# A change to a kernel

A Trainium2 kernel in raw Bass. Each change is traced through the code before it is run; then its result is given, and at the end why.

## The inputs

From the reference program:

~~~python
D_MODEL = 1024
BATCH = 1
SEQ = 512
DEPTH = 2
DEC_BATCH = 8
DEC_SEQ = 4
PAST_LEN = 2048
PAGE_SIZE = 128
N_A_LAYERS = DEPTH // 2
N_B_LAYERS = DEPTH - N_A_LAYERS
POOL_WINDOWS = (2, 4, 8, 16)
POOL_GROUPS = len(POOL_WINDOWS)
POOL_GROUP_DIM = D_MODEL // POOL_GROUPS
POOL_PAD = max(POOL_WINDOWS) - 1
DIL_PATTERNS = ((128, 1), (512, 4), (2048, 16))
N_DIL_GROUPS = len(DIL_PATTERNS)
HEAD_DIM = 64
HEADS_PER_GROUP = D_MODEL // 128
N_HEADS = N_DIL_GROUPS * HEADS_PER_GROUP
ATTN_GROUP_WIDTH = HEADS_PER_GROUP * HEAD_DIM
Q_WIDTH = N_DIL_GROUPS * ATTN_GROUP_WIDTH
KV_WIDTH = 2 * Q_WIDTH
N_BUCKETS = 32
MAX_DISTANCE = 2048
D_FF = ((8 * D_MODEL // 3 + 127) // 128) * 128
ALPHA = (2.0 * DEPTH) ** 0.25
BETA = (8.0 * DEPTH) ** -0.25
LN_EPS = 1e-5
Q_BLOCK = 128
NEG = -1e30
kernel_name = 'yoco_pool_dilated_macaron_deepnorm_step'
_drawn_inputs = setup_inputs
def setup_inputs(seed: int = 0) -> dict:
    key = jax.random.key(seed)
    ks = jax.random.split(key, 20)
    def nrm(k, shape, scale):
        return jax.random.normal(k, shape, jnp.float32) * scale
    x_prompt = nrm(ks[0], (BATCH, SEQ, D_MODEL), 1.0)
    x_sample = nrm(ks[1], (DEC_BATCH, DEC_SEQ, D_MODEL), 1.0)
    state_pool = nrm(ks[2], (N_A_LAYERS, DEC_BATCH, POOL_PAD, D_MODEL), 1.0)
    caches = [nrm(ks[3 + g], (DEC_BATCH, min(w, PAST_LEN), 2, HEADS_PER_GROUP, HEAD_DIM), 1.0)
              for g, (w, _) in enumerate(DIL_PATTERNS)]
    ln_g = 1.0 + nrm(ks[6], (DEPTH, 3, D_MODEL), 0.05)
    ln_b = nrm(ks[7], (DEPTH, 3, D_MODEL), 0.02)
    ffn_w13 = nrm(ks[8], (DEPTH, 2, D_MODEL, 2 * D_FF), D_MODEL ** -0.5)
    ffn_w2 = nrm(ks[9], (DEPTH, 2, D_FF, D_MODEL), (D_FF ** -0.5) * BETA)
    pool_w_in = nrm(ks[10], (N_A_LAYERS, D_MODEL, D_MODEL), D_MODEL ** -0.5)
    pool_w_grp = nrm(ks[11], (N_A_LAYERS, POOL_GROUPS, POOL_GROUP_DIM, POOL_GROUP_DIM), POOL_GROUP_DIM ** -0.5)
    pool_scale = 1.0 + nrm(ks[12], (N_A_LAYERS, D_MODEL), 0.1)
    pool_w_out = nrm(ks[13], (N_A_LAYERS, D_MODEL, D_MODEL), (D_MODEL ** -0.5) * BETA)
    kv_scale = jnp.array([1.0, BETA], jnp.float32)[None, None, :, None]
    attn_w_kv = (nrm(ks[14], (D_MODEL, N_DIL_GROUPS, 2, ATTN_GROUP_WIDTH), D_MODEL ** -0.5) * kv_scale).reshape(D_MODEL, KV_WIDTH)
    attn_w_q = nrm(ks[15], (N_B_LAYERS, D_MODEL, Q_WIDTH), D_MODEL ** -0.5)
    attn_w_o = nrm(ks[16], (N_B_LAYERS, ATTN_GROUP_WIDTH, D_MODEL), (ATTN_GROUP_WIDTH ** -0.5) * BETA)
    rel_bias = nrm(ks[17], (N_BUCKETS, N_HEADS), 0.3)
    return {'x_prompt': x_prompt, 'x_sample': x_sample, 'state_pool': state_pool,
            'cache_kv_w128': caches[0], 'cache_kv_w512': caches[1], 'cache_kv_w2048': caches[2],
            'ln_g': ln_g, 'ln_b': ln_b, 'ffn_w13': ffn_w13, 'ffn_w2': ffn_w2,
            'pool_w_in': pool_w_in, 'pool_w_grp': pool_w_grp, 'pool_scale': pool_scale, 'pool_w_out': pool_w_out,
            'attn_w_kv': attn_w_kv, 'attn_w_q': attn_w_q, 'attn_w_o': attn_w_o, 'rel_bias': rel_bias}
def setup_inputs(seed=0):
    import zlib
    import numpy as np
    out = dict(_drawn_inputs(seed))
    spreads = {}
    factors = {'cache_kv_w128': 3.27, 'cache_kv_w512': 3.046, 'cache_kv_w2048': 3.248, 'rel_bias': 6.792}
    for name, (base, spread) in spreads.items():
        noise = np.random.default_rng([zlib.crc32(name.encode()), seed]).standard_normal(out[name].shape)
        drawn = base * np.exp(spread * noise) if base else spread * noise
        out[name] = __import__('jax').numpy.asarray(drawn.astype(out[name].dtype))
    for name, factor in factors.items():
        out[name] = (out[name] * factor).astype(out[name].dtype)
    return out
~~~

## The kernel

This version passes the check below. Parts that the changes do not touch are left out, as marked.

~~~python
import math
from contextlib import ExitStack
import concourse.bass as bass
import numpy as np
from concourse import mybir
F32 = mybir.dt.float32
F32R = mybir.dt.float32r
ACT = mybir.ActivationFunctionType
ALU = mybir.AluOpType
AX_X = mybir.AxisListType.X
P = 128
D, SEQ, DEC_B, DEC_S = 1024, 512, 8, 4
SAMP = DEC_B * DEC_S
T = SEQ + SAMP
HALF = T // 2
DC = D // P
FF = 2816
FC = FF // P
KH = FC // 2
PAD = 15
DH = 64
HEADS = 8
GW = HEADS * DH
GC = GW // P
NG = 3
DIL = (1, 4, 16)
WIN = (128, 512, 2048)
NKEY = 129
NBUCKET, MAXDIST = 32, 2048
QB = SEQ // P
ALPHA = (2.0 * 2) ** 0.25
LN_EPS = 1e-5 / ALPHA ** 2
NEG = -1e30
RP = 384
SK = NG * (P + SAMP)
NCK = 9
BW = 16 + SAMP
PG, PB, PS = 0, 48, 96
NPAR = 104
STAGES = [("up0", 22, 8), ("down0", 8, 11), ("pin", 4, 8), ("pgrp", 1, 8), ("pout", 4, 8),
          ("up1", 22, 8), ("down1", 8, 11), ("up2", 22, 8), ("down2", 8, 11),
          ("q", 6, 8), ("kv", 12, 8), ("wo", 4, 4), ("up3", 22, 8), ("down3", 8, 11)]
EARLY = 3
ACCS = 2 * (DC - 1)
RES = ("down0", "pout", "down1", "down2", "wo", "down3")
UNITS = {n: u for n, u, _ in STAGES}
KT = {n: k for n, _, k in STAGES}
FIRST, AFTER = {}, {}
# ... lines 49 to 53 left out
def t5_bucket(dist):
    exact = NBUCKET // 2
    if dist < exact:
        return dist
    return min(exact + int(math.log(dist / exact) / math.log(MAXDIST / exact) * (NBUCKET - exact)), NBUCKET - 1)
# ... lines 59 to 91 left out
def first_turn(i):
    return isinstance(i, int) and i == 0
class Steps:
    def __init__(self, sem):
        self.sem, self.n, self.i, self.start = sem, 0, None, 0
    def add(self, instruction, k=1):
        instruction.then_inc(self.sem, k)
        self.n += k
    def value(self):
        if self.i is None:
            return self.n
        return self.start + self.per * self.i + (self.n - self.start)
    def turn(self, i, per):
        self.i, self.per, self.start = i, per, self.n
    def turns(self, count):
        assert self.n - self.start == self.per, (self.n - self.start, self.per)
        self.n, self.i = self.start + count * self.per, None
def build(nc, A, O):
    ctx = ExitStack()
    def sb(where, name, shape, dt=F32):
        return where.enter_context(nc.sbuf_tensor("t_" + name, shape, dt))
    def sem(name):
        return ctx.enter_context(nc.semaphore(name))
    with ctx:
        x = sb(ctx, "stream", [P, DC, T])
        rw = ExitStack()
        v_c = [sb(rw, f"cached_v{s}", [P, NCK - 1, GW]) for s in range(2)]
        rw.close()
        raw = [sb(ctx, f"w_raw{s}", [P, KH, P]) for s in range(2)]
        whi = [sb(ctx, f"w_hi{s}", [P, KH, P], F32R) for s in range(2)]
        wlo = [sb(ctx, f"w_lo{s}", [P, KH, P], F32R) for s in range(2)]
        ident = sb(ctx, "ident", [P, P])
        invd = sb(ctx, "inv_d", [P, P])
        par = sb(ctx, "params", [P, NPAR])
        eps = sb(ctx, "eps", [P, 1])
        root = sb(ctx, "root", [P, 1])
        rq = ExitStack()
        q_hi = sb(rq, "q_rows_hi", [SAMP, 2 * GW], F32R)
        sel = [sb(rq, "one_hot0", [SAMP, DEC_S, P], F32R)]
        rq.close()
        elem = sb(ctx, "elementwise", [P, 3 * T])
        sg, hf, sq = (elem[:, j * T:(j + 1) * T] for j in range(3))
        tab = sb(ctx, "bias_rows", [HEADS, NG, RP])
        s_bias = sb(ctx, "samp_bias", [P, NG * (P + BW)])
        s_sc = sb(rq, "samp_scores", [P, NG, 256])
        q_lo = sb(rq, "q_rows_lo", [SAMP, 2 * GW], F32R)
        sel += [sb(rq, "one_hot1", [SAMP, DEC_S, P], F32R)]
        rq.close()
        work = sb(ctx, "work", [P, 5 * T])
        accs, accq, mean, var, rstd = (work[:, j * T:(j + 1) * T] for j in range(5))
        s_row = work[:, 768:768 + 2 * SK].rearrange("p (k n) -> p k n", k=2)
        p_b = [work[:, n * NCK * 32:(n + 1) * NCK * 32].rearrange("p (t n) -> p t n", t=NCK) for n in range(2)]
        o_s = work[0:2 * 32, 768:768 + GW]
        s_stat = work[:, 1920:1928]
        s_nk = work[0:SAMP, 1928:1928 + NG * 256]
        p_key = elem[:, 0:NG * 256]
        p_nk = elem[0:SAMP, NG * 256:2 * NG * 256]
        hist = sb(ctx, "history", [P, DC, DEC_B * PAD])
        inv = sb(ctx, "inv_count", [P, 4, 16])
# ... lines 151 to 180 left out
        kvt = [sb(hq, f"kv_feat{s}", [P, T]) for s in range(2)]
# ... lines 182 to 204 left out
        kv_n = sb(rx, "kv_new", [SAMP, NG * 2 * GW])
# ... lines 206 to 216 left out
        ps = [ctx.enter_context(nc.psum_tensor(f"pair{j}", [P, 2, 512], F32)) for j in range(4)]
        pa, pb, pc, pd = ps
        def halves(t):
            return t[:, :, 0:HALF]
        def split(t):
            return t.rearrange("p (a n) -> p a n", a=2)
        kt_d = nc.dram_tensor("scratch_kt", [NG * GC, P, SEQ], F32)
        kv0_d = nc.dram_tensor("scratch_kv0", [SEQ, 2 * GW], F32)
        xs_d = nc.dram_tensor("scratch_x_parts", [2, P, DC * T], F32)
        tab_d = nc.dram_tensor("scratch_bias_rows", [NG, HEADS, P, RP], F32)
# ... lines 227 to 269 left out
        kv_t = [sem(f"kv_transposed{s}") for s in range(2)]
        kv_tok = [sem(f"kv_tok_ready{s}") for s in range(2)]
        kt_out = [sem(f"kt_stored{s}") for s in range(2)]
        kv_out = [sem(f"kv_stored{s}") for s in range(2)]
# ... lines 274 to 284 left out
        q_evac = sem("q_evac")
        kvn_out = sem("kv_new_stored")
        cached_in = [sem(f"cached_in{s}") for s in range(2)]
        value_in = [sem(f"value_in{s}") for s in range(2)]
        pb_zero = sem("samp_probs_zero")
        os_t = sem("samp_outputs_turned")
        qbd_ok = sem("q_blocks_ready")
        qb_ok = sem("q_blocks_b_ready")
        kc_t = sem("cached_keys_turned")
        kc_ok = sem("cached_keys_evacuated")
        kc_used = sem("cached_keys_used")
        qrow_t = sem("q_rows_turned")
        qhi_ok = sem("q_rows_hi")
        qlo_ok = sem("q_rows_lo")
        q_cast = sem("q_on_all_partitions")
        kq_used = sem("cached_keys_summed")
        kq_made = sem("cached_keys_times_q")
        snk_mm = sem("samp_new_scores")
        snk_ok = sem("samp_new_scores_evacuated")
        srow_t = sem("samp_rows_turned")
        srow_ok = sem("samp_rows_evacuated")
        smax_ok = sem("samp_max")
        sexp_ok = sem("samp_exp")
        snorm_ok = sem("samp_probs")
        pkey_t = sem("samp_probs_turned")
# ... lines 310 to 337 left out
        def rows(w):
            return w.rearrange("(k p) n -> p k n", p=P)
# ... lines 340 to 344 left out
        def unit_source(stage, s, i):
            if stage[:2] == "up":
                return w13[int(stage[2])][:, :, bass.ds(FF * s + i * P, P)]
            if stage[:4] == "down":
                return w2[int(stage[4])][:, KH * s:KH * (s + 1), bass.ds(i * P, P)]
            if stage == "pgrp":
                return w_grp[:, :, s * P:(s + 1) * P]
            w = {"pin": w_pin, "pout": w_pout, "kv": w_kv, "q": w_q, "wo": w_o}[stage]
            return w[:, :, bass.ds(2 * i * P + s * P, P)]
        block = ctx.enter_context(nc.Block())
        @block.sync
        def _(sp):
            def load(dst, src, s, k=16):
                sp.dma_start(dst, src).then_inc(s, k)
# ... lines 359 to 372 left out
            def stream(stage, i):
                for s in range(2):
                    if not (stage == "up0" and first_turn(i)):
                        sp.wait_ge(lo_made[s], FIRST[stage] + i)
                    sp.dma_start(raw[s][:, 0:KT[stage], :], unit_source(stage, s, i)).then_inc(raw_in[s], 16)
            def stream_all(stage, start=0):
                with sp.Fori(start, UNITS[stage]) as i:
                    stream(stage, i)
# ... lines 381 to 384 left out
            for g in range(NG):
                sp.dma_start(tab_d.ap()[g],
                             tab[:, g, :].unsqueeze(1).to_broadcast([HEADS, P, RP])).then_inc(tab_out, 16)
                stream("up0", 3 + g)
            sp.dma_start(O["pool_s"][0, :, 0:PAD - DEC_S, :], A["state_pool"][0, :, DEC_S:PAD, :]).then_inc(done, 16)
            stream_all("up0", 3 + NG)
            for stage in ("down0", "pin", "pgrp", "pout", "up1", "down1"):
# ... lines 392 to 395 left out
            for n, part in enumerate((xhi, xlo)):
                sp.dma_start(xs_d.ap()[n], part[:].rearrange("p c t -> p (c t)").bitcast(F32)).then_inc(xs_out, 16)
            stream_all("up2", 2)
            stream_all("down2")
# ... lines 400 to 402 left out
            for n, part in enumerate((yhi, ylo)):
                sp.dma_start(part[:].rearrange("p c t -> p (c t)").bitcast(F32), xs_d.ap()[n]).then_inc(xs_in, 16)
            stream_all("q", 1)
            def kt_store(i, s):
                g, j = i // 4, i % 4
                if j < 2:
                    sp.wait_ge(kv_evac[s], i + 1)
                    sp.dma_start(kt_d.ap()[g * GC + 2 * j + s], kvt[s][:, 0:SEQ]).then_inc(kt_out[s], 16)
            def kv_store(i, s):
                g, col = i // 4, ((i % 4) * 2 + s) * P
                sp.wait_ge(kv_tok[s], 2 * i + 2)
                if g == 0:
                    sp.dma_start(kv0_d.ap().rearrange("(j p) n -> p j n", p=P)[:, :, col:col + P],
# ... lines 416 to 423 left out
            def bias0(r, h, first=False):
                if not first:
                    sp.wait_ge(s_ok, HEADS * (r - 1) + 4 * h + 4)
                for c in range(QB):
                    k0 = P if c == 0 else 0
                    sp.dma_start(b0[32 * c:32 * c + 32, 4 * h:4 * h + 4, k0:256],
                                 bass.AP(tensor=tab_d, offset=4 * h * P * RP + P - 1 - r + k0,
                                         ap=[[RP - 4, 32], [P * RP, 4], [1, 256 - k0]])).then_inc(b0_in[h], 16)
# ... lines 432 to 451 left out
            for g in range(NG):
                sp.dma_start(O[f"kv_s{g}"].rearrange("b t k h d -> (b t) (k h d)"),
                             kv_n[:, g * 2 * GW:(g + 1) * 2 * GW]).then_inc(kvn_out, 16)
            for s in range(2):
                sp.wait_ge(w_used[s], FIRST["wo"])
# ... lines 457 to 489 left out
        def _(pe):
            def products(out, s, kt, hi, lo, first=True, last=True, each=None, at=0):
                for k in range(kt):
                    if each:
                        each(k)
                    for n, (w, a) in enumerate(((whi[s], hi), (whi[s], lo), (wlo[s], hi))):
                        for j in range(2):
                            m = nc.tensor.matmul(out[:, j, 0:HALF], w[:, at + k, :], a(k)[:, j * HALF:(j + 1) * HALF],
                                                 start=first and k == 0 and n == 0,
                                                 stop=last and k == kt - 1 and n == 2)
                return m
            def stream_x(k):
                return xhi[:, k, :]
            def stream_xl(k):
                return xlo[:, k, :]
# ... lines 505 to 519 left out
            for c in range(DC):
# ... lines 521 to 524 left out
                nc.tensor.transpose(ps[c % 2][:, 1, 0:SAMP], xtok[0:SAMP, 4, c * P:(c + 1) * P],
                                    ident[0:SAMP, 0:SAMP]).then_inc(in_t, 1)
            pe.wait_ge(ptok_in, 48)
            nc.tensor.transpose(pc[:, 0, 0:NPAR], ptok[:], ident[0:NPAR, 0:NPAR]).then_inc(par_t, 1)
            def up(stage, ready):
                f, base = int(stage[2]), FIRST[stage]
                def turn(i):
                    pe.wait_ge(lo_made[0], base + i + 1)
                    pe.wait_ge(gate_silu, FC * f + i)
                    products(pa, 0, DC, stream_x, stream_xl).then_inc(w_used[0], 1)
                    pe.wait_ge(lo_made[1], base + i + 1)
                    pe.wait_ge(h_made, FC * f + i)
                    products(pb, 1, DC, stream_x, stream_xl).then_inc(w_used[1], 1)
                first_units(stage, ready)
                with pe.Fori(1, FC) as i:
                    turn(i)
            def down(stage):
                f, base = int(stage[4]), FIRST[stage]
                def chunk(i, out, first=False):
                    for s in range(2):
                        pe.wait_ge(lo_made[s], base + i + 1)
                        if first:
                            pe.wait_ge(h_lo_made, FC * f + (KH if s == 0 else FC))
                        elif s == 0:
                            pe.wait_ge(res_made, DC * RES.index(stage) + i - 1)
                        products(out, s, KH, lambda k: hhi[:, KH * s + k, :], lambda k: hlo[:, KH * s + k, :],
                                 first=s == 0, last=s == 1).then_inc(w_used[s], 1)
# ... lines 552 to 558 left out
                def turn(i, first):
                    for s in range(2):
                        pe.wait_ge(lo_made[s], base + i + 1)
                        if not first:
                            evac(s, i)
                        products(ps[s], s, KT[stage], hi, lo, each=each if first and s == 0 else None) \
                            .then_inc(w_used[s], 1)
# ... lines 566 to 571 left out
            def norm(stage):
                n = RES.index(stage)
                def add(out, a, first):
                    for j in range(2):
                        m = nc.tensor.matmul(out[:, j, 0:HALF], invd[:], a[:, j * HALF:(j + 1) * HALF],
                                             start=first, stop=not first)
                    return m
# ... lines 579 to 581 left out
                pe.wait_ge(res_made, DC * (n + 1))
                add(pc, x[:, DC - 1, :], False).then_inc(stats, 1)
                pe.wait_ge(sq_made, DC * (n + 1))
                add(pd, sq, False).then_inc(stats, 1)
            pe.wait_ge(st_in, 16)
            for c in range(DC):
# ... lines 588 to 638 left out
            ready += DC
            linear("q", stream_x, stream_xl, lambda s, i: pe.wait_ge(q_evac, 2 * i - 1 + s), ready)
            def kv_units(s, i, first=False, each=None):
                pe.wait_ge(lo_made[s], FIRST["kv"] + i + 1)
                if not first:
                    pe.wait_ge(kv_evac[s], i)
                products(ps[s], s, DC, lambda k: yhi[:, k, :], lambda k: ylo[:, k, :], each=each) \
                    .then_inc(w_used[s], 1)
            def kv_transposes(s, i, first=False):
                pe.wait_ge(kv_evac[s], i + 1)
                if not first:
                    pe.wait_ge(kv_tok[s], 2 * i)
                for j in range(QB):
                    nc.tensor.transpose(ps[2 + s][:, 0, j * P:(j + 1) * P], kvt[s][:, j * P:(j + 1) * P], ident[:])
                nc.tensor.matmul(pc[SAMP * s:SAMP * (s + 1), 1, 0:P], kvt[s][:, SEQ:T], ident[:], start=True,
                                 stop=True).then_inc(kv_t[s], 1)
            def turn_keys(b, s):
                pe.wait_ge(cached_in[s], 24 * (b - s) + 48)
                if not first_turn(b):
                    pe.wait_ge(kq_made, (NCK - 1) * b)
                for c in range(GC):
                    m = nc.tensor.transpose(pd[:, 1, c * P:(c + 1) * P], cached[s][:, 0, c * P:(c + 1) * P], ident[:])
                m.then_inc(kc_t, 1)
            def key_scores(b, s):
                pe.wait_ge(qb_ok, b + 1)
                pe.wait_ge(kc_ok, b + 1)
                for c in range(GC):
                    at = HALF + c * 2 * DEC_S
                    m = nc.tensor.matmul(pa[:, 1, at:at + 2 * DEC_S], k_t[:, c * P:(c + 1) * P], q_b[s][:, c, :],
                                         start=False, stop=False,
                                         skip_group_check=True)
                m.then_inc(kc_used, 1)
            def cast_queries(b, s, t):
                g, i = (t - 1) // 4, (t - 1) % 4
                if t == 1:
                    pe.wait_ge(qb_ok, b + 1)
                    pe.wait_ge(kc_ok, b + 1)
                else:
                    pe.wait_ge(kq_made, (NCK - 1) * b + t - 1)
                for n, part in enumerate((q_hi, q_lo)):
                    m = nc.tensor.matmul(pd[:, 1, :], sel[s][:, i, :], part[:, g * GW:(g + 1) * GW], start=n == 0,
                                         stop=n == 1)
                m.then_inc(q_cast, 1)
            def kv_turn(i, b=None, s=0):
                def each0(k):
                    if k == 0:
                        turn_keys(b, s)
                    if k == 2:
                        key_scores(b, s)
                    if k % 2:
                        cast_queries(b, s, (k + 1) // 2)
                def each1(k):
                    if k % 2:
                        cast_queries(b, s, (k + 1) // 2 + 4)
                kv_units(0, i, each=None if b is None else each0)
                kv_transposes(1, i - 1)
                kv_units(1, i, each=None if b is None else each1)
                kv_transposes(0, i)
            pe.wait_ge(q_evac, NG * GC)
            for g in range(2):
                for c in range(GC):
                    m = nc.tensor.transpose(pc[0:SAMP, g, c * P:(c + 1) * P], qt[:, (g + 1) * GC + c, SEQ:T], ident[:])
            m.then_inc(qrow_t, 1)
            pe.wait_ge(xs_in, 32)
            kv_units(0, 0, True)
            kv_units(1, 0, True)
            pe.wait_ge(qlo_ok, 1)
            kv_transposes(0, 0, True)
            kv_units(0, 1)
            kv_transposes(1, 0, True)
            kv_units(1, 1)
            kv_transposes(0, 1)
            kv_turn(2, 0, 0)
            kv_turn(3, 1, 1)
            with pe.Fori(1, DEC_B // 2) as n:
                kv_turn(2 * n + 2, 2 * n, 0)
                kv_turn(2 * n + 3, 2 * n + 1, 1)
            kv_turn(10)
            kv_turn(11)
            kv_transposes(1, UNITS["kv"] - 1)
            def scores(r, h, first):
                c, lo = h // 2, DH * (h % 2)
                out = pa[:, h % 2, :]
                hd = slice(lo, lo + DH)
                if h % 2 == 0:
                    pe.wait_ge(qk_ok, GC * r + c + 1)
# ... lines 725 to 729 left out
                for b in range(QB):
                    q = q_r[hd, c, 32 * b:32 * b + 32]
                    rows_ = slice(32 * b, 32 * b + 32)
                    if b == 0:
                        for half in range(2):
# ... lines 735 to 767 left out
            for s in range(2):
                pe.wait_ge(kv_tok[s], 2 * UNITS["kv"])
            for g in range(NG):
                for k in range(2):
# ... lines 772 to 784 left out
            def sample_values(r, s, tiles):
                for t in tiles:
                    if t == 0:
                        pe.wait_ge(value_in[s], 48 * r + 48)
                        pe.wait_ge(pb_ok, 2 * r + s + 1)
                        if s == 0 and not first_turn(r):
                            pe.wait_ge(sv_evac, r)
                    m = nc.tensor.matmul(pd[32 * s:32 * s + 32, 0, :], p_b[s][:, t, :],
                                         v_c0[s][:] if t == 0 else v_c[s][:, t - 1, :],
                                         start=t == 0, stop=t == NCK - 1)
                    if t == NCK - 1:
                        m.then_inc(sv_done, 1)
            def sample_outputs(r):
                pe.wait_ge(sv_evac, r + 1)
                if not first_turn(r):
                    pe.wait_ge(ots_ok, r)
                for c in range(GC):
                    own = ident[0:64, 0:64].rearrange("p (b c n) -> p b c n", b=2, c=GC)[:, :, c, :]
                    m = nc.tensor.matmul(pd[:, 1, c * 16:(c + 1) * 16], o_s[:, c * P:(c + 1) * P], own,
                                         start=True, stop=True)
                m.then_inc(os_t, 1)
            def turn_probs(r, h, first):
                pe.wait_ge(p_ok, HEADS * r + h + 1)
                if not (first and h < 2):
                    pe.wait_ge(pt_ok, HEADS * r + h - 1)
                for k in range(4):
                    m = nc.tensor.transpose(pb[:, h % 2, k * P:(k + 1) * P], p_p[h % 2][:, k * P:(k + 1) * P], ident[:])
                m.then_inc(pt_done, 1)
# ... lines 813 to 876 left out
        def _(act):
            step = Steps(act_step)
            def round_hi(stage, s, i):
                if stage is None:
                    return
                u = FIRST[stage] + i
                act.wait_ge(raw_in[s], 16 * (u + 1))
                if not (stage == "up0" and first_turn(i)):
                    act.wait_ge(w_used[s], u)
                nc.scalar.activation(whi[s][:, 0:KT[stage], :], raw[s][:, 0:KT[stage], :], ACT.Copy) \
                    .then_inc(hi_made[s], 1)
            def turns(n, stage, body):
                body(0, stage, 1)
                with act.Fori(1, n - 1) as i:
                    body(i, stage, i + 1)
                body(n - 1, AFTER[stage], 0)
# ... lines 893 to 901 left out
            act.wait_ge(par_t, 1)
            nc.scalar.activation(par[:], pc[:, 0, 0:NPAR], ACT.Copy).then_inc(par_ok, 1)
            act.wait_ge(tab_mm, 1)
            for g, src in enumerate((pa[:, 0, :], pa[:, 1, :], pb[:, 0, :])):
                nc.scalar.activation(tab[:, g, :], src[0:HEADS, 0:RP], ACT.Copy).then_inc(tab_evac, 1)
            act.wait_ge(sb_mm, 1)
            nc.scalar.activation(s_bias[:, 0:NG * P], pc[:, 0, 0:NG * P], ACT.Copy).then_inc(sb_evac, 1)
            act.wait_ge(st_t, 1)
            nc.scalar.activation(hist[:].rearrange("p (a c) n -> p a (c n)", a=2), pd[:, :, 0:4 * DEC_B * PAD],
# ... lines 911 to 913 left out
                def turn(i, nxt, j):
                    if first_turn(i):
                        round_hi(nxt, 0, j)
                    act.wait_ge(w_used[0], base + i + 1)
                    if not first_turn(i):
                        act.wait_ge(h_made, FC * f + i)
                    nc.scalar.activation(split(sg[:]), halves(pa), ACT.Silu).then_inc(gate_silu, 1)
                    if not first_turn(i):
                        round_hi(nxt, 0, j)
                    round_hi(nxt, 1, j)
                    act.wait_ge(h_made, FC * f + i + 1)
                    nc.scalar.activation(hhi[:, i, :], hf[:], ACT.Copy).then_inc(h_hi_made, 1)
                turns(FC, stage, turn)
            def square(stage, c, i):
                act.wait_ge(res_made, DC * RES.index(stage) + i + 1)
                if not first_turn(i):
                    act.wait_ge(acc_made, ACCS * RES.index(stage) + 2 * i)
                nc.scalar.activation(sq[:], x[:, c, :], ACT.Square).then_inc(sq_made, 1)
            def root_table():
                nc.scalar.activation(root[:], eps[:], ACT.Sqrt)
            def down(stage):
                def turn(i, nxt, j):
                    round_hi(nxt, 0, j)
                    round_hi(nxt, 1, j)
                    square(stage, i, i)
                root_table()
                turns(DC, stage, turn)
            def norm(stage, k):
                act.wait_ge(stats, 2 * RES.index(stage) + 1)
                nc.scalar.activation(split(var[:]), halves(pc), ACT.Square).then_inc(ln_sq, 1)
                nc.scalar.activation(split(mean[:]), halves(pc), ACT.Copy).then_inc(ln_mean, 1)
                act.wait_ge(ln_var, RES.index(stage) + 1)
                nc.scalar.activation(rstd[:], var[:], ACT.Sqrt, bias=eps[:, 0:1]).then_inc(ln_std, 1)
# ... lines 947 to 997 left out
            def residual_pair(stage):
                def turn(i, nxt, j):
                    for s in range(2):
                        round_hi(nxt, s, j)
                        square(stage, 2 * i + s, 2 * i + s)
                root_table()
                turns(UNITS[stage], stage, turn)
# ... lines 1005 to 1014 left out
            def q_turn(i, nxt, j):
                for s in range(2):
                    act.wait_ge(w_used[s], FIRST["q"] + i + 1)
                    nc.scalar.activation(split(qt[:, 2 * i + s, :]), halves(ps[s]), ACT.Copy, scale=DH ** -0.5) \
                        .then_inc(q_evac, 1)
                    round_hi(nxt, s, j)
            turns(UNITS["q"], "q", q_turn)
            def kv_chunk(s, i, stored, nxt, j, first=False, keys=None, b=None):
                act.wait_ge(w_used[s], FIRST["kv"] + i + 1)
                if not first:
                    act.wait_ge(kv_t[s], i)
                    act.wait_ge(kt_out[s], 16 * stored)
                if keys is not None:
                    nc.scalar.activation(kn_t[:, bass.ds(keys + s, 1), :], ps[s][:, 1:2, HALF - SAMP:HALF], ACT.Copy)
                if b is not None and s == 0:
                    nc.scalar.activation(s_sc[:, 0, bass.ds(32 * b, 32)], pa[:, 1, HALF:HALF + 32], ACT.Copy)
                nc.scalar.activation(split(kvt[s][:]), halves(ps[s]), ACT.Copy).then_inc(kv_evac[s], 1)
                round_hi(nxt, s, j)
            def kv_tokens(s, i, first=False):
                act.wait_ge(kv_t[s], i + 1)
                if not first:
                    act.wait_ge(kv_out[s], 32 * i)
                nc.scalar.activation(kvp[s][:].rearrange("p j n -> p (j n)"), ps[2 + s][:, 0, :], ACT.Copy) \
                    .then_inc(kv_tok[s], 1)
                nc.scalar.activation(kv_n[:, bass.ds((2 * i + s) * P, P)], pc[SAMP * s:SAMP * (s + 1), 1, 0:P],
                                     ACT.Copy) \
                    .then_inc(kv_tok[s], 1)
            def kv_turn(i, stored, nxt, j, keys=None, b=None):
                kv_chunk(0, i, stored, nxt, j, keys=keys, b=b)
                kv_tokens(1, i - 1)
                kv_chunk(1, i, stored, nxt, j, keys=keys, b=b)
                kv_tokens(0, i)
            act.wait_ge(qrow_t, 1)
            nc.scalar.activation(q_hi[:], pc[0:SAMP].rearrange("p a n -> p (a n)"), ACT.Copy).then_inc(qhi_ok, 1)
            kv_chunk(0, 0, 0, "kv", 1, True, keys=0)
            kv_chunk(1, 0, 0, "kv", 1, True, keys=0)
            kv_tokens(0, 0, True)
            kv_chunk(0, 1, 1, "kv", 2, keys=2)
            kv_tokens(1, 0, True)
            kv_chunk(1, 1, 1, "kv", 2, keys=2)
            kv_tokens(0, 1)
            for g in range(NG):
                if g:
                    with act.Fori(0, 2) as i:
                        kv_turn(i + 4 * g, i + 2 * g, "kv", i + 4 * g + 1, keys=2 * i + 4 * g, b=i + 4 * g - 2)
                if g < 2:
# ... lines 1061 to 1072 left out
            act.wait_ge(pkey_t, 1)
            for dst, src in ((p_key, pb[:]), (p_nk, pd[0:SAMP])):
                nc.scalar.activation(dst[:, 0:512], src[:, 0, :], ACT.Copy).then_inc(pkey_ok, 1)
                nc.scalar.activation(dst[:, 512:768], src[:, 1, 0:256], ACT.Copy).then_inc(pkey_ok, 1)
            def exps(r, h, first):
                act.wait_ge(s_ok, HEADS * r + h + 1)
                if not (first and h < 2):
                    act.wait_ge(pt_done, HEADS * r + h - 1)
                nc.scalar.activation(p_p[h % 2][:], s_p[h % 2][:], ACT.Exp, bias=a_stat[:, 1, r, h:h + 1],
                                     accum_out=a_stat[:, 2, r, h:h + 1]).then_inc(p_ok, 1)
            def turned(r, h, first):
                act.wait_ge(pt_done, HEADS * r + h + 1)
                if not (first and h < 2):
                    act.wait_ge(pv_done, HEADS * r + h - 1)
                nc.scalar.activation(pt_p[h % 2][:], pb[:, h % 2, :], ACT.Copy).then_inc(pt_ok, 1)
# ... lines 1088 to 1118 left out
        def _(dve):
            step = Steps(dve_step)
            def round_lo(stage, s, i):
                if stage is None:
                    return
                k = KT[stage]
                dve.wait_ge(hi_made[s], FIRST[stage] + i + 1)
                nc.vector.tensor_tensor(wlo[s][:, 0:k, :], raw[s][:, 0:k, :], whi[s][:, 0:k, :].bitcast(F32),
                                        ALU.subtract).then_inc(lo_made[s], 1)
            def turns(n, stage, body):
                body(0, stage, 1)
                with dve.Fori(1, n - 1) as i:
                    body(i, stage, i + 1)
                body(n - 1, AFTER[stage], 0)
# ... lines 1133 to 1136 left out
            def x_low(chunks):
                for c in chunks:
                    dve.wait_ge(in_evac, c + 1)
                    nc.vector.tensor_tensor(xlo[:, c, :], x[:, c, :], xhi[:, c, :].bitcast(F32), ALU.subtract) \
                        .then_inc(x_ready, 1)
# ... lines 1142 to 1147 left out
            def heads(g):
                return rbx[:, g * HEADS:(g + 1) * HEADS].rearrange("k (c h) -> k c h", c=GC).unsqueeze(1) \
                    .to_broadcast([n, 4, GC, 2])
# ... lines 1151 to 1157 left out
            dve.wait_ge(sb_mm, 1)
            nc.vector.tensor_tensor(s_bias[:, NG * P:], pc[:, 1, 0:NG * BW], smask[:], ALU.add).then_inc(sbn_ok, 1)
            def up(stage):
                f, base = int(stage[2]), FIRST[stage]
                def turn(i, nxt, j):
                    round_lo(nxt, 0, j)
                    dve.wait_ge(w_used[1], base + i + 1)
                    dve.wait_ge(gate_silu, FC * f + i + 1)
                    if not first_turn(i):
                        dve.wait_ge(h_lo_made, FC * f + i)
                    nc.vector.tensor_tensor(split(hf[:]), split(sg[:]), halves(pb), ALU.mult).then_inc(h_made, 1)
                    round_lo(nxt, 1, j)
                    dve.wait_ge(h_hi_made, FC * f + i + 1)
                    nc.vector.tensor_tensor(hlo[:, i, :], hf[:], hhi[:, i, :].bitcast(F32), ALU.subtract) \
                        .then_inc(h_lo_made, 1)
                turns(FC, stage, turn)
            def residual(stage, out, c, scale, s, used):
                dve.wait_ge(w_used[s], used)
                nc.vector.scalar_tensor_tensor(out=split(x[:, c, :]), in0=halves(out), scalar=scale,
                                               in1=split(x[:, c, :]), op0=ALU.mult, op1=ALU.add) \
                    .then_inc(res_made, 1)
            def down(stage):
                base = FIRST[stage]
                def pair(i, last):
                    for h in range(2):
                        nxt, j = (AFTER[stage], 0) if last and h else (stage, i + h + 1)
                        round_lo(nxt, 0, j)
                        residual(stage, ps[h], i + h, 0.5 / ALPHA, 1, base + i + h + 1)
                        round_lo(nxt, 1, j)
                with dve.Fori(0, DC - 2, 2) as i:
                    pair(i, False)
                pair(DC - 2, True)
            def norm(stage, last=False):
                dve.wait_ge(stats, 2 * RES.index(stage) + 2)
                dve.wait_ge(ln_sq, RES.index(stage) + 1)
                nc.vector.tensor_tensor(split(var[:]), halves(pd), split(var[:]), ALU.subtract).then_inc(ln_var, 1)
                dve.wait_ge(ln_mean, RES.index(stage) + 1)
                for c in range(EARLY):
# ... lines 1196 to 1207 left out
            def low(stage, c):
                dve.wait_ge(ln_x, DC * RES.index(stage) + c + 1)
                nc.vector.tensor_tensor(xlo[:, c, :], x[:, c, :], xhi[:, c, :].bitcast(F32), ALU.subtract) \
                    .then_inc(x_ready, 1)
# ... lines 1212 to 1259 left out
            for c in range(DC):
                dve.wait_ge(z_scaled, c + 1)
                nc.vector.tensor_tensor(zlo[:, c, :], (sg, hf)[c % 2][:], zhi[:, c, :].bitcast(F32), ALU.subtract) \
                    .then_inc(z_ready, 1)
                if c >= DC - 2:
                    round_lo("pout", c % 2, 0)
            def residual_pair(stage):
                def turn(i, nxt, j):
                    for s in range(2):
                        residual(stage, ps[s], 2 * i + s, 1.0 / ALPHA, s, FIRST[stage] + i + 1)
                        round_lo(nxt, s, j)
                turns(UNITS[stage], stage, turn)
            residual_pair("pout")
            norm("pout")
            dve.wait_ge(utok_out, 32)
            up("up1")
            down("down1")
            norm("down1")
            up("up2")
            down("down2")
            norm("down2")
            def q_turn(i, nxt, j):
                round_lo(nxt, 0, j)
                round_lo(nxt, 1, j)
            turns(UNITS["q"], "q", q_turn)
            dve.wait_ge(qhi_ok, 1)
            nc.vector.tensor_tensor(q_lo[:], pc[0:SAMP].rearrange("p a n -> p (a n)"), q_hi[:].bitcast(F32), ALU.subtract) \
                .then_inc(qlo_ok, 1)
            def times(b, s, t):
                dve.wait_ge(q_cast, (NCK - 1) * b + t)
                m = nc.vector.tensor_tensor(kq[t % 2][:], pd[:, 1, :], cached[s][:, t, :], ALU.mult)
                m.then_inc(kq_made, 1)
            def summed(b, t):
                g, i = (t - 1) // 4 + 1, (t - 1) % 4
                dve.wait_ge(kq_made, (NCK - 1) * b + t)
                own = s_sc[:, g, bass.ds(32 * b, 32)].rearrange("p (c i h) -> p c i h", c=GC, h=2)[:, :, i, :]
                nc.vector.reduce_sum(own, kq[t % 2][:].rearrange("p (c h d) -> p c h d", c=GC, h=2), axis=AX_X) \
                    .then_inc(kq_used, 1)
            def kv_turn(i, nxt, j, b=None, s=0):
                if b is None:
                    round_lo("kv", 1, i)
                    round_lo(nxt, 0, j)
                    return
                dve.wait_ge(kc_t, b + 1)
                if not first_turn(b):
                    dve.wait_ge(kc_used, b)
                nc.vector.tensor_copy(k_t[:], pd[:, 1, :]).then_inc(kc_ok, 1)
                for t in range(1, NCK):
                    if t > 2:
                        dve.wait_ge(kq_used, (NCK - 1) * b + t - 2)
                    elif not first_turn(b):
                        dve.wait_ge(kq_used, (NCK - 1) * b)
                    times(b, s, t)
                    if t == 2:
                        round_lo("kv", 1, i)
                    if t == 6:
                        round_lo(nxt, 0, j)
                    summed(b, t)
# ... lines 1318 to 1329 left out
            def qk_tile(r, c):
                q = qt[:, :, 0:SEQ].rearrange("p (g c) (q r) -> p g c q r", g=NG, r=QB)
                k = kt12[:].rearrange("p (g c) (q r) -> p g c q r", g=2, r=QB)
                for g in range(NG):
                    nc.vector.tensor_copy(q_r[:, g * GC + c, :], q[:, g, c, :, r])
                for g in range(2):
                    m = nc.vector.tensor_copy(k_r[:, g * GC + c, :], k[:, g, c, :, r])
                m.then_inc(qk_ok, 1)
# ... lines 1338 to 1367 left out
            def sample_values(r):
                dve.wait_ge(sv_done, 2 * r + 2)
                if not first_turn(r):
                    dve.wait_ge(os_t, r)
                nc.vector.tensor_copy(o_s, pd[0:64, 0, :]).then_inc(sv_evac, 1)
            def sample_outputs(r):
                dve.wait_ge(os_t, r + 1)
                for h in range(2):
                    part = slice(DH * h, DH * h + DH)
                    dst = ot[part, :, bass.ds(SEQ + 2 * DEC_S * r, 2 * DEC_S)]
                    src = pd[part, 1, 0:GC * 16].rearrange("p (c t h) -> p c t h", c=GC, h=2)
                    m = nc.vector.tensor_tensor(dst, src[:, :, :, h], dst, ALU.add)
                m.then_inc(ots_ok, 1)
# ... lines 1381 to 1435 left out
        def _(pool):
            def sums(stage):
                nc.gpsimd.memset(accs[:], 0.0).then_inc(acc_zero, 1)
                nc.gpsimd.memset(accq[:], 0.0).then_inc(acc_zero, 1)
                pool.wait_ge(acc_zero, 2 * RES.index(stage) + 2)
                base = RES.index(stage)
                def add(c):
                    if not first_turn(c):
                        pool.wait_ge(acc_made, ACCS * base + 2 * c)
                    pool.wait_ge(res_made, DC * base + c + 1)
                    nc.gpsimd.tensor_tensor(accs[:], accs[:], x[:, c, :], ALU.add).then_inc(acc_made, 1)
                    pool.wait_ge(sq_made, DC * base + c + 1)
                    nc.gpsimd.tensor_tensor(accq[:], accq[:], sq[:], ALU.add).then_inc(acc_made, 1)
                add(0)
                with pool.Fori(1, DC - 1) as c:
                    add(c)
            def centre(stage):
                pool.wait_ge(stats, 2 * RES.index(stage) + 2)
                pool.wait_ge(ln_mean, RES.index(stage) + 1)
                for c in range(EARLY, DC):
                    nc.gpsimd.tensor_tensor(x[:, c, :], x[:, c, :], mean[:], ALU.subtract).then_inc(ln_sub, 1)
            sums("down0")
            centre("down0")
            pool.wait_ge(utok_ok, 1)
            pool.dma_start(O["pool_p"][0, 0, :, :], utok[0:PAD, :]).then_inc(utok_out, 16)
            pool.dma_start(O["pool_s"][0, :, PAD - DEC_S:PAD, :], utok[PAD:PAD + SAMP, :]).then_inc(utok_out, 16)
            sums("pout")
            centre("pout")
# ... lines 1464 to 1467 left out
            c0 = A["cache_kv_w128"].rearrange("b p k h d -> b p k (h d)")
            c1 = A["cache_kv_w512"].rearrange("b (p i) k h d -> b p i k (h d)", i=DIL[1])
            c2 = A["cache_kv_w2048"].rearrange("b (p i) k h d -> b p i k (h d)", i=DIL[2])
            def load(b, first, rest, kv, into):
                pool.dma_start(first, c0[b, :, kv, :]).then_inc(into, 16)
                pool.dma_start(rest[:, 0:4, :], c1[b, :, :, kv, :]).then_inc(into, 16)
                pool.dma_start(rest[:, 4:8, :], c2[b, :, 0:DEC_S, kv, :]).then_inc(into, 16)
            def load_keys(b, s):
                load(b, cached[s][:, 0, :], cached[s][:, 1:NCK, :], 0, cached_in[s])
            def load_values(b, s):
                load(b, v_c0[s][:], v_c[s], 1, value_in[s])
            def queries(b, s):
                nc.gpsimd.tensor_copy(sel[s][:], ident[0:SAMP, bass.ds(DEC_S * b, DEC_S)].unsqueeze(2)
                                      .to_broadcast([SAMP, DEC_S, P]))
                nc.gpsimd.tensor_copy(q_b[s][:], q_bd[:, 0:GC, bass.ds(2 * DEC_S * b, 2 * DEC_S)]).then_inc(qb_ok, 1)
            for s in range(2):
                pool.wait_ge(w_used[s], FIRST["kv"])
            load_keys(0, 0)
            load_keys(1, 1)
            nc.gpsimd.memset(q_bd[:], 0.0).then_inc(qbd_ok, 1)
            pool.wait_ge(qbd_ok, 1)
            pool.wait_ge(q_evac, NG * GC)
            for h in range(2):
                part = slice(DH * h, DH * h + DH)
                nc.gpsimd.tensor_copy(q_bd[part].rearrange("p c (t h) -> p c t h", h=2)[:, :, :, h],
                                      qt[part, :, SEQ:T]).then_inc(qbd_ok, 1)
            pool.wait_ge(qbd_ok, 3)
            queries(0, 0)
            queries(1, 1)
            with pool.Fori(1, DEC_B // 2) as n:
                for s in range(2):
                    pool.wait_ge(kq_made, (NCK - 1) * (2 * n + s - 1))
                    queries(2 * n + s, s)
                    load_keys(2 * n + s, s)
            for s in range(2):
                pool.wait_ge(w_used[s], FIRST["wo"])
            pool.wait_ge(v_in, 16 * NG)
            load_values(0, 0)
            pool.wait_ge(kq_used, (NCK - 1) * DEC_B)
            load_values(1, 1)
            def probs(b, s):
                own = p_key.rearrange("p (g n) -> p g n", g=NG)[:, :, bass.ds(32 * b, 32)]
                nc.gpsimd.tensor_copy(p_b[s][:, 0, :], own[:, 0, :])
                own = own.rearrange("p g (c i h) -> p g c i h", c=GC, h=2)
                tiles = p_b[s][:, 1:, :].rearrange("p (g i) n -> p g i n", g=2)
                for i in range(DEC_S):
                    m = nc.gpsimd.tensor_copy(
                        tiles[:, :, i, :].rearrange("p g (c i h) -> p g c i h", c=GC, h=2)[:, :, :, i, :],
                        own[:, 1:, :, i, :])
                m.then_inc(pb_ok, 1)
            pool.wait_ge(srow_t, 1)
            for s in range(2):
                nc.gpsimd.memset(p_b[s], 0.0).then_inc(pb_zero, 1)
            pool.wait_ge(pb_zero, 2)
            pool.wait_ge(pkey_ok, 4)
            probs(0, 0)
            probs(1, 1)
            with pool.Fori(1, DEC_B // 2) as n:
                for s in range(2):
                    pool.wait_ge(sv_done, 2 * n + s - 1)
                    load_values(2 * n + s, s)
                    probs(2 * n + s, s)
            pool.wait_ge(o_ready, GC)
            sums("wo")
            centre("wo")
            sums("down3")
            centre("down3")
OUTPUTS = [("y_p", (1, SEQ, D)), ("y_s", (DEC_B, DEC_S, D)), ("pool_p", (1, 1, PAD, D)), ("pool_s", (1, DEC_B, PAD, D)),
# ... lines 1536 to 1538 left out
def kernel(**inputs):
# ... lines 1540 to 1543 left out
    for name, a in {**inputs, **shape_constants()}.items():
        a = np.ascontiguousarray(a)
        arrays["in_" + name] = a
        A[name] = nc.dram_tensor("in_" + name, a.shape, mybir.dt.from_np(a.dtype), kind="ExternalInput").ap()
    for name, shape in OUTPUTS:
        O[name] = nc.dram_tensor("out_" + name, shape, F32, kind="ExternalOutput").ap()
# ... lines 1550 to 1553 left out
~~~

## The check

Each version is built for the chip and then run in the instruction-level simulator with its race detector on. The run must end, and the outputs must be finite and agree with the reference within bounds. A version can fail by a data race, a semaphore race, a deadlock, NaN or inf, wrong values, a read of memory that it has not written, or a refusal by the build. The simulator fills memory that was never written with NaN and refuses most reads of bytes that still belong to an earlier tile. The race detector takes semaphore waits and drains, with what follows from them, as order. Queue order serves between TensorE's matmuls and transposes, except in the row-tile case below; on another engine it does not order a compute instruction's write after an earlier compute instruction's read, whatever the distance. It also counts as data races, when nothing orders them, two engines on one PSUM bank and 32-partition quadrant, reads included; two matmuls from different row tiles of one tiling mode into one bank and quadrant; and two Pool instructions in which different Q7 cores both read or both write the same 16 partitions, the cores being counted from each operand's start partition. A wait on an engine's compute instruction covers its earlier compute instructions. Most reads of SBUF or PSUM bytes last written under another tensor's name are refused, padding included.

## Change 1, to the kernel above

~~~diff
--- before.py
+++ after.py
@@ -126,16 +126,16 @@
         eps = sb(ctx, "eps", [P, 1])
         root = sb(ctx, "root", [P, 1])
         rq = ExitStack()
-        q_hi = sb(rq, "q_rows_hi", [SAMP, 2 * GW], F32R)
-        sel = [sb(rq, "one_hot0", [SAMP, DEC_S, P], F32R)]
+        q_hl = sb(rq, "q_rows", [P, 2 * GW], F32R)
+        sel = [sb(rq, "one_hot0", [P, DEC_S, P], F32R)]
         rq.close()
         elem = sb(ctx, "elementwise", [P, 3 * T])
         sg, hf, sq = (elem[:, j * T:(j + 1) * T] for j in range(3))
         tab = sb(ctx, "bias_rows", [HEADS, NG, RP])
         s_bias = sb(ctx, "samp_bias", [P, NG * (P + BW)])
         s_sc = sb(rq, "samp_scores", [P, NG, 256])
-        q_lo = sb(rq, "q_rows_lo", [SAMP, 2 * GW], F32R)
-        sel += [sb(rq, "one_hot1", [SAMP, DEC_S, P], F32R)]
+        sel += [sb(rq, "one_hot1", [P, DEC_S, P], F32R)]
+        id2 = sb(rq, "ident_twice", [2 * SAMP, SAMP])
         rq.close()
         work = sb(ctx, "work", [P, 5 * T])
         accs, accq, mean, var, rstd = (work[:, j * T:(j + 1) * T] for j in range(5))
@@ -294,6 +294,7 @@
         kc_ok = sem("cached_keys_evacuated")
         kc_used = sem("cached_keys_used")
         qrow_t = sem("q_rows_turned")
+        qsel_ok = sem("one_hots_zeroed")
         qhi_ok = sem("q_rows_hi")
         qlo_ok = sem("q_rows_lo")
         q_cast = sem("q_on_all_partitions")
@@ -648,10 +649,11 @@
                 pe.wait_ge(kv_evac[s], i + 1)
                 if not first:
                     pe.wait_ge(kv_tok[s], 2 * i)
+                if not (first and s == 0):
+                    pe.wait_ge(kv_tok[1 - s], 2 * (i + s))
                 for j in range(QB):
                     nc.tensor.transpose(ps[2 + s][:, 0, j * P:(j + 1) * P], kvt[s][:, j * P:(j + 1) * P], ident[:])
-                nc.tensor.matmul(pc[SAMP * s:SAMP * (s + 1), 1, 0:P], kvt[s][:, SEQ:T], ident[:], start=True,
-                                 stop=True).then_inc(kv_t[s], 1)
+                nc.tensor.transpose(pc[0:SAMP, 1, s * P:(s + 1) * P], kvt[s][:, SEQ:T], ident[:]).then_inc(kv_t[s], 1)
             def turn_keys(b, s):
                 pe.wait_ge(cached_in[s], 24 * (b - s) + 48)
                 if not first_turn(b):
@@ -675,10 +677,8 @@
                     pe.wait_ge(kc_ok, b + 1)
                 else:
                     pe.wait_ge(kq_made, (NCK - 1) * b + t - 1)
-                for n, part in enumerate((q_hi, q_lo)):
-                    m = nc.tensor.matmul(pd[:, 1, :], sel[s][:, i, :], part[:, g * GW:(g + 1) * GW], start=n == 0,
-                                         stop=n == 1)
-                m.then_inc(q_cast, 1)
+                nc.tensor.matmul(pd[:, 1, :], sel[s][:, i, :], q_hl[:, g * GW:(g + 1) * GW], start=True, stop=True) \
+                    .then_inc(q_cast, 1)
             def kv_turn(i, b=None, s=0):
                 def each0(k):
                     if k == 0:
@@ -703,6 +703,7 @@
             kv_units(0, 0, True)
             kv_units(1, 0, True)
             pe.wait_ge(qlo_ok, 1)
+            pe.wait_ge(qsel_ok, 3)
             kv_transposes(0, 0, True)
             kv_units(0, 1)
             kv_transposes(1, 0, True)
@@ -1036,8 +1037,7 @@
                     act.wait_ge(kv_out[s], 32 * i)
                 nc.scalar.activation(kvp[s][:].rearrange("p j n -> p (j n)"), ps[2 + s][:, 0, :], ACT.Copy) \
                     .then_inc(kv_tok[s], 1)
-                nc.scalar.activation(kv_n[:, bass.ds((2 * i + s) * P, P)], pc[SAMP * s:SAMP * (s + 1), 1, 0:P],
-                                     ACT.Copy) \
+                nc.scalar.activation(kv_n[:, bass.ds((2 * i + s) * P, P)], pc[0:SAMP, 1, s * P:(s + 1) * P], ACT.Copy) \
                     .then_inc(kv_tok[s], 1)
             def kv_turn(i, stored, nxt, j, keys=None, b=None):
                 kv_chunk(0, i, stored, nxt, j, keys=keys, b=b)
@@ -1045,7 +1045,7 @@
                 kv_chunk(1, i, stored, nxt, j, keys=keys, b=b)
                 kv_tokens(0, i)
             act.wait_ge(qrow_t, 1)
-            nc.scalar.activation(q_hi[:], pc[0:SAMP].rearrange("p a n -> p (a n)"), ACT.Copy).then_inc(qhi_ok, 1)
+            nc.scalar.activation(q_hl[0:SAMP, :], pc[0:SAMP].rearrange("p a n -> p (a n)"), ACT.Copy).then_inc(qhi_ok, 1)
             kv_chunk(0, 0, 0, "kv", 1, True, keys=0)
             kv_chunk(1, 0, 0, "kv", 1, True, keys=0)
             kv_tokens(0, 0, True)
@@ -1283,8 +1283,8 @@
                 round_lo(nxt, 1, j)
             turns(UNITS["q"], "q", q_turn)
             dve.wait_ge(qhi_ok, 1)
-            nc.vector.tensor_tensor(q_lo[:], pc[0:SAMP].rearrange("p a n -> p (a n)"), q_hi[:].bitcast(F32), ALU.subtract) \
-                .then_inc(qlo_ok, 1)
+            nc.vector.tensor_tensor(q_hl[SAMP:2 * SAMP, :], pc[0:SAMP].rearrange("p a n -> p (a n)"),
+                                    q_hl[0:SAMP, :].bitcast(F32), ALU.subtract).then_inc(qlo_ok, 1)
             def times(b, s, t):
                 dve.wait_ge(q_cast, (NCK - 1) * b + t)
                 m = nc.vector.tensor_tensor(kq[t % 2][:], pd[:, 1, :], cached[s][:, t, :], ALU.mult)
@@ -1477,13 +1477,21 @@
             def load_values(b, s):
                 load(b, v_c0[s][:], v_c[s], 1, value_in[s])
             def queries(b, s):
-                nc.gpsimd.tensor_copy(sel[s][:], ident[0:SAMP, bass.ds(DEC_S * b, DEC_S)].unsqueeze(2)
-                                      .to_broadcast([SAMP, DEC_S, P]))
+                nc.gpsimd.tensor_copy(sel[s][0:2 * SAMP], id2[:, bass.ds(DEC_S * b, DEC_S)].unsqueeze(2)
+                                      .to_broadcast([2 * SAMP, DEC_S, P]))
                 nc.gpsimd.tensor_copy(q_b[s][:], q_bd[:, 0:GC, bass.ds(2 * DEC_S * b, 2 * DEC_S)]).then_inc(qb_ok, 1)
             for s in range(2):
                 pool.wait_ge(w_used[s], FIRST["kv"])
             load_keys(0, 0)
             load_keys(1, 1)
+            for h in range(2):
+                part = slice(SAMP * h, SAMP * h + SAMP)
+                nc.gpsimd.tensor_copy(id2[part], ident[part, part]).then_inc(qsel_ok, 1)
+            nc.gpsimd.memset(q_hl[2 * SAMP:P, :].bitcast(F32), 0.0)
+            for s in range(2):
+                m = nc.gpsimd.memset(sel[s][2 * SAMP:P].bitcast(F32), 0.0)
+            m.then_inc(qsel_ok, 1)
+            pool.wait_ge(qsel_ok, 3)
             nc.gpsimd.memset(q_bd[:], 0.0).then_inc(qbd_ok, 1)
             pool.wait_ge(qbd_ok, 1)
             pool.wait_ge(q_evac, NG * GC)
~~~

### Trace

1. The diff by hunk.
 - Allocation: `q_hi`/`q_lo` become `q_hl` [128,1024] F32R; both `sel` grow to 128 partitions; `id2` [64,32] is new.
 - Semaphore `qsel_ok` is new.
 - PE `kv_transposes`: waits on `kv_tok[1 - s]`; the sample transpose goes to `pc[0:32, 1, s*128:(s+1)*128]`.
 - PE `cast_queries`: one K=128 matmul replaces two K=32 ones.
 - PE waits `qsel_ok` 3 before the first `kv_transposes`.
 - ACT `kv_tokens` reads the new place; ACT writes `q_hl[0:32]`.
 - DVE writes `q_hl[32:64]`.
 - Pool: `queries` reads `id2`; `id2` is filled, and upper rows of `q_hl` and `sel` are zeroed.

2. Space and aliases. `rq.close()` frees each group before `elem` or `work`. Group one: 4096 + 2048 = 6144 B under `elem`'s 3·544·4 = 6528. Group two: `s_sc` 3072, `sel[1]` 2048, `id2` 128 = 5248 B under `work`'s 10880. Both are covered, so nothing beyond them moves. In `work`, `sel[1]` now sits at bytes 3072..5120 (`accq`, `mean`) and `id2` at 5120..5248 (`mean`).

3. Can the early Pool writes hit live `sq`, `accq` or `mean`? Formerly Pool's first write to `sel` came after `q_evac`; now writes follow only `pool.wait_ge(w_used[s], FIRST["kv"])`. That value means all q units have been multiplied. They take `xhi`/`xlo`, whose `x_ready` follows `ln_x`, which needs `ln_sub`, the last reads of `mean`, and the stats matmuls that read `accq` and `sq`. The exact norm lines are partly left out, but the normalised stream is what q consumes. What remains between `w_used` and `q_evac` is ACT copying `ps` to `qt`, outside both regions. Ordered.

4. Is every byte of the new operands written under its own name? `q_hl`: rows 0..31 by ACT, `qhi_ok`; 32..63 by DVE, `qlo_ok`; 64..127 by Pool memset. `sel[s]`: rows 0..63 by `queries`, announced by `qb_ok`; 64..127 by memset. PE has `qlo_ok` 1, `qsel_ok` 3 and `qb_ok` b+1 before the first cast. `id2` rows 0..31 come from `ident[0:32,0:32]`, rows 32..63 from `ident[32:64,32:64]`. No NaN from stale rows meets the K=128 sum.

5. Values. For b=0, i=1, columns 4b..4b+3 of `id2` have row 1 and row 33 set in column 1, so the output is hi[1]+lo[1] on all 128 partitions. For b=7, i=3: rows 31 and 63, column 31. The same sum as before.

6. `qsel_ok`: increments 1 and 2 by the copies, 3 by the last memset, all Pool; both waiters ask for the full total 3. Pool needs only `w_used` from PE before that, and PE has issued all q units by then, so no cycle.

7. Q7 cores. The Trainium skill's GPSIMD page says consecutive Pool instructions are no barrier between cores. `id2[32:64]` is written by cores 0,1, counted from the start; `queries` reads `id2[0:64]` with cores 2,3 there. The memsets on 64..127 use cores 0..3, whereas `memset(q_bd[:])` uses 4..7. Does something separate them? `pool.wait_ge(qsel_ok, 3)` does. Among the five new instructions, partitions 0..31, 32..63 and 64..127 are each handled by one core assignment. Against the earlier full-height `centre`, the `w_used` chain orders. The h=1 `q_bd` copy on 64..127 is separated from full-height `q_b` copies by `qbd_ok` 3. In `queries`, a 0:64 access beside a full one uses the same cores.

8. Reuse of `sel` and `id2`. `queries(2,0)` waits `kq_made` ≥ 8: all eight products of b=0 exist, so its casts ended. At n=3, s=1 the wait is 48, b=5 finished. Later `s_row` (bytes 3072..6912) overlays `sel[1]` and `id2`. Its evacuation follows `srow_t` from PE, which is behind all casts and `qb_ok` 8, hence Pool's last `id2` read. `s_nk` starts at byte 7712, past both.

9. PSUM `pc` bank 1, quadrant 0, now takes both s. Can PE write one half while ACT reads the other, which the PSUM page calls a collision even at disjoint columns?
 - (0,0): follows `qlo_ok`, which follows `qhi_ok`; no reader left.
 - (1,0): `kv_tok[0]` ≥ 2, the second increment being the `kv_n` copy of (0,0).
 - (0,1): `kv_tok[1]` ≥ 2, copy of (1,0) done.
 - (1,1): `kv_tok[0]` ≥ 4. (0,6): `kv_tok[1]` ≥ 12. (1,11): `kv_tok[0]` ≥ 24.
 Each wait names exactly the previous tenant; `kv_tok[s]` ≥ 2i covers the same half. Bank 1 has one party at a time.

10. Do these waits close a cycle? ACT order: `kv_chunk(0,i)`, `kv_tokens(1,i-1)`, `kv_chunk(1,i)`, `kv_tokens(0,i)`. PE at (1,i-1) needs `kv_tokens(0,i-1)`, fed by PE's (0,i-1), already issued, and `kv_out[0]` ≥ 32(i-1). That store is of unit i-2. SP's exact order is partly left out, but anything SP could await from lo_made[0] of unit i+1 needs `round_hi` in ACT's `kv_chunk(0,i)`, which is itself behind `kv_tokens(0,i-1)`, so the old version would have stuck too. `lo_made[1]` of unit i comes at DVE t=2, fed by casts in `kv_units(0,i)`, issued before the wait. PE at (0,i) needs `kv_tokens(1,i-1)`, fed by (1,i-1) and `kv_units(0,i)`, both earlier. No cycle for i=1, 6 or 11.

11. Legality. The new transpose is fp32 [128,32] to [32,128] in PSUM, the form used for `qt`. DVE's subtract has one PSUM and one SBUF input, both at partition 0, and output at 32; only one tensor is from PSUM, and a start at 32 with 32 partitions fits a quadrant. The Vector page's hang needs two SBUF inputs, absent here. Pool touches only SBUF. The memsets view F32R as F32; the DMAs into `yhi`/`ylo` use the same view before F32R matmuls, and zero needs no rounding. Whether the builder treats a memset producer alike is not stated by the Trainium skill; a small remainder.

12. DVE writing `q_hl[32:64]` over old `elem` bytes: readers of `sg`, `hf`, `sq` precede q, and `qhi_ok` carries that through `qrow_t`. Later users of `pc` await `kv_tok` 24 for both s, so `pc` is free.

13. Weighing: no fault found. The riskiest new access is the shared quadrant of `pc` bank 1; `pe.wait_ge(kv_tok[1 - s], 2 * (i + s))` closes it. The Pool core overlap is closed by `pool.wait_ge(qsel_ok, 3)`. A pass is forecast, with slight doubt over the F32R memset.

Verdict before the run: it passes the check (chance of passing: 85 in 100).

### Result

The version passed the check. It also gave the right result on a Trainium2 chip.

## Why change 1 passed

A near version was refused by the build:

~~~text
AssertionError: memset: ap has dtype dt.float32r, which MEMSET cannot write (the compiler back end fails NEFF generation with NCC_IXCG864, an ISA check); memset a float32 bitcast of the access pattern instead, ap.bitcast(dt.float32), which fills it with the constant's float32 bits (a float32r matmul truncates the low 12 mantissa bits of whatever the tile holds)
  line 1558, in kernel: build(nc, A, O)
  line 1435, in build: @block.gpsimd
  line 1490, in _: nc.gpsimd.memset(q_hl[2 * SAMP:P, :], 0.0)
~~~

From that version to this one:

~~~diff
--- before.py
+++ after.py
@@ -1488,7 +1488,7 @@
                 part = slice(SAMP * h, SAMP * h + SAMP)
                 nc.gpsimd.tensor_copy(id2[part], ident[part, part]).then_inc(qsel_ok, 1)
-            nc.gpsimd.memset(q_hl[2 * SAMP:P, :], 0.0)
+            nc.gpsimd.memset(q_hl[2 * SAMP:P, :].bitcast(F32), 0.0)
             for s in range(2):
-                m = nc.gpsimd.memset(sel[s][2 * SAMP:P], 0.0)
+                m = nc.gpsimd.memset(sel[s][2 * SAMP:P].bitcast(F32), 0.0)
             m.then_inc(qsel_ok, 1)
             pool.wait_ge(qsel_ok, 3)
~~~

The K=128 matmul in `cast_queries` reads all 128 rows of `q_hl` and `sel[s]`, but the queries fill only rows 0 to 63. Rows 64 to 127 need zeros under those names, and both tensors are F32R. The lines that keep this right are `nc.gpsimd.memset(q_hl[2 * SAMP:P, :].bitcast(F32), 0.0)` and `m = nc.gpsimd.memset(sel[s][2 * SAMP:P].bitcast(F32), 0.0)`.

The near version lacks both casts. Its build stops at the `q_hl` line: "ap has dtype dt.float32r, which MEMSET cannot write". The `sel` line has the same form, but no run reached it. The rule comes from the message: MEMSET takes a float32 view. The message also says that an F32R matmul truncates the low 12 mantissa bits, which leaves zero unchanged.

`pe.wait_ge(qsel_ok, 3)` puts the zeros ahead of the casts, and `pool.wait_ge(qsel_ok, 3)` parts the offset-core writes of `id2` from `queries`. In `pc` bank 1 both halves now share quadrant 0. There `pe.wait_ge(kv_tok[1 - s], 2 * (i + s))` holds PE until ACT has copied the other half. Versions without these waits were not run.

The trace in hindsight. The forecast was right. Steps 4, 7 and 9 decided it, and step 11 reached the memset view. Recounted: 6144 B under 6528, 5248 B under 10880, and the `kv_tok` waits 2, 2, 4, 12 and 24. Step 12 partly rests on left-out lines: the place of several calls against the `kv_tok` wait of 24 is not printed; the printed output of `scores` is `pa`, so it does not bear on `pc`. Steps 3 and 10 also lean on the unprinted norm and store lines. The result settles step 11's doubt: the builder accepts an F32R tensor zeroed through a float32 view, and refuses the direct memset.

To carry over. When a matmul is padded to more contraction rows in F32R operands, check that every pad row is zeroed under the operand's own name, that a memset doing so goes through a float32 bitcast, and that the matmul waits for it. When two PSUM results move into one quadrant of a bank, check that each writer waits for the other result's reader.
